# A change to a kernel

A Trainium2 kernel in raw Bass. Each change is traced through the code before it is run; then its result is given, and at the end why.

## The inputs

From the reference program:

~~~python
D_MODEL = 1024
BATCH = 1
SEQ = 512
DEPTH = 1
EPS = 1e-6
D_FF = 4 * D_MODEL
M_HEADS = 4
M_DV = D_MODEL // 8
M_DQK = M_DV // 2
M_CONV = 5
M_CHUNK = 128
A_HEADS = 4
A_NOPE = D_MODEL // 8
A_ROPE = D_MODEL // 16
A_DV = D_MODEL // 8
A_DH = A_NOPE + A_ROPE
Q_LORA = D_MODEL // 4
KV_LORA = D_MODEL // 8
ROPE_THETA = 10000.0
Q_BLOCK = 128
M_QK_W = M_HEADS * M_DQK
M_V_W = M_HEADS * M_DV
N_GATES = 4 * M_HEADS
D_MIX = M_HEADS * M_DV + A_HEADS * A_DV
IN_WIDTHS = (M_QK_W, M_QK_W, M_V_W, M_V_W, N_GATES, Q_LORA, KV_LORA, A_ROPE)
D_IN = M_QK_W * 2 + M_V_W * 2 + N_GATES + Q_LORA + KV_LORA + A_ROPE
ATTN_HEADS = 4
QK_DIM = 64
V_DIM = 2 * QK_DIM
ATTN_WIDTH = ATTN_HEADS * V_DIM
ROPE_DIM = QK_DIM // 4
ROPE_THETA_2 = 500000.0
HYENA_WIDTH = D_MODEL // 2
HYENA_ORDER = 2
FILTER_BANDS = 16
FILTER_EMB = 2 * FILTER_BANDS + 1
FILTER_HIDDEN = 64
DECAY_TARGET = 1e-2
FAST_DECAY_PCT = 0.3
SLOW_DECAY_PCT = 1.5
Q_COLS = ATTN_HEADS * 2 * QK_DIM
V_COLS = ATTN_WIDTH
def setup_inputs(seed=0):
    out = dict(first_inputs(seed))
    for name, value in second_inputs(seed + 1).items():
        if name != "x":
            out[name + "_2"] = value
    return out
def setup_inputs(seed=0):
    import zlib
    import numpy as np
    out = dict(_drawn_inputs(seed))
    spreads = {}
    factors = {'g_mix_norm': 3.462,
     'conv_b': 24.017,
     'g_mlstm_out': 5.836,
     'g_cq': 8.0,
     'g_ckv': 8.0,
     'g_q': 8.0,
     'g_k': 8.0,
     'g_ffn_norm': 2.9,
     'norm1_g_2': 6.399,
     'short_conv_b_2': 8.0,
     'q_norm_g_2': 8.0,
     'k_norm_g_2': 23.219,
     'lambda_q1_2': 42.627,
     'lambda_k1_2': 23.628,
     'lambda_q2_2': 7.674,
     'lambda_k2_2': 200.0,
     'subln_g_2': 200.0,
     'filt_b1_2': 8.0,
     'filt_b2_2': 8.0,
     'filt_b3_2': 8.0,
     'filt_freq_2': 8.0,
     'norm2_g_2': 15.886}
    for name, (base, spread) in spreads.items():
        noise = np.random.default_rng([zlib.crc32(name.encode()), seed]).standard_normal(out[name].shape)
        drawn = base * np.exp(spread * noise) if base else spread * noise
        out[name] = __import__('jax').numpy.asarray(drawn.astype(out[name].dtype))
    for name, factor in factors.items():
        out[name] = (out[name] * factor).astype(out[name].dtype)
    return out
~~~

## The kernel

This version passes the check below. Parts that the changes do not touch are left out, as marked.

~~~python
import collections
import itertools
from contextlib import ExitStack
import numpy as np
import concourse.bass as bass
from concourse import mybir
# ... lines 7 to 12 stand in the diff
P = 128
EPS = 1e-6
CHUNK = 2048
SMALL = [
    ("ident", 128), ("mfw", 128), ("mbw", 128), ("iota", 64),
    ("gmix", 8), ("gcq", 2), ("gckv", 1), ("gffn", 8), ("n1", 8), ("n2", 8),
# ... lines 19 to 29 left out
class Line:
# ... lines 31 to 33 left out
    def step(self, *key):
        self.n += 1
        if key:
            self.at[key] = (self.name, self.n)
        return self.sems[self.name], 1
    def also(self, *key):
        self.at[key] = (self.name, self.n)
    def wait_ge(self, *key):
        if not self.final and key not in self.at:
            return
        name, v = self.at[key]
        if v > self.passed.get(name, 0):
            self.e.wait_ge(self.sems[name], v)
            self.passed[name] = v
    def own(self):
        if self.n > self.passed.get(self.name, 0):
            self.e.wait_ge(self.sems[self.name], self.n)
            self.passed[self.name] = self.n
    def mark(self, what):
        self.at[what, self.name] = (self.name, self.n)
    def wait_ge_all(self, what, but=""):
        for name in ("pe", "dve", "act", "pool"):
            if name != but:
                self.wait_ge(what, name)
def view(v, *shape):
    k = "abcde"[:len(shape)]
    return v.rearrange("p (" + " ".join(k) + ") -> p " + " ".join(k),
                       **{x: y for x, y in zip(k[:-1], shape[:-1])})
class Tile:
    def __init__(self, src, shape, lo):
        self.src, self.shape, self.lo = src, shape, lo
# ... lines 65 to 76 left out
NS, NB = 6, 3
class Weights:
    def __init__(self, I):
# ... lines 80 to 97 left out
        self.router = [Tile(I["w_router"], [P, 256], None)]
        self.ex = {(k, e): expert_tiles(I[k][0], e) for e in range(16) for k in ("w_gate", "w_up", "w_down")}
# ... lines 100 to 104 left out
        t += self.out2[0] + self.out2[1] + self.router + self.ex["w_gate", 0]
# ... lines 106 to 115 left out
    def place(self):
        held = [self.filt[0], self.fout[0], self.tabF[0], self.tabI[0]]
        freed = [x for x in self.all if x not in held]
        freed.insert(freed.index(self.ff2[1][1][-1]) + 1, held[0])
        i = freed.index(self.qkv2[0][1]) + 1
        freed[i:i] = held[1:]
        slots, highs = [(s, None) for s in range(3)], [(h, None) for h in range(2)]
        split = [x for x in freed if x.lo]
        queue = split[:]
        for x in (x for x in self.all if x.lo):
            while not highs:
                y = queue.pop(0)
                highs.append((y.high, y))
                if y is self.o[1]:
                    highs.append((2, None))
            x.high, x.high_before = highs.pop(0)
            if x.high_before:
                x.high_after = ("used", x.high_before.n)
            elif x.high == 2:
                self.opened, x.high_after = x, ("mm", "bo", 15)
        last = split[-NB:]
        for x in self.all:
            while not slots:
                y = freed.pop(0)
                used = ("used", y.n)
                slots.append((y.slot, used))
                if y is self.o[1]:
                    slots += [(s, ("mm", "qR", 3)) for s in range(3, NS)]
                if y in last:
                    slots.append((NS + y.high, used))
                if y is self.out2[1][1]:
                    slots += [(NS + NB + k, used) for k in (0, 1, 3, 4, 5)]
                if y is self.router[0]:
                    slots.append((NS + NB + 2, ("router rows",)))
            x.slot, x.before = slots.pop(0)
    def follow(self, x):
        return [y for y in self.all if y.high_before is x]
def program(nc, I, out, at, final):
    ctx = ExitStack()
    with ctx:
        def sb(name, shape, dt=F):
# ... lines 157 to 165 left out
        st = sb("st", [P, 512])
        base = (nc.sbuf_base + 127) // 128 * 128
        LW = (nc.sbuf_usable_end - base) // 4
        names = itertools.count()
        def place(off, n, shape=None, dt=F):
            assert off + n <= LW, (off + n, LW)
            v = nc.alloc_sbuf_tensor_at(f"m{next(names)}", [P, n], dt, offset=base + 4 * off)[:, :]
            return v if shape is None else view(v, *shape)
        top = [0]
        def A(n, shape=None, dt=F):
            o = top[0]
            top[0] += (n + 7) // 8 * 8
            return place(o, n, shape, dt)
        banks = [ctx.enter_context(nc.psum_tensor(f"bank{i}", [P, 512], F)) for i in range(8)]
        def sm(name, a=0, b=None, rows=P):
            o, c = SOFF[name]
            return small[0:rows, o + a:o + (c if b is None else b)]
        ident = sm("ident")
# ... lines 184 to 190 left out
        LW8 = LW // 8 * 8
        BASE = (NS + NB) * CHUNK
        mark_e = BASE + 12288
# ... lines 194 to 209 left out
        top[0] = BASE
        yT = A(4096, (8, 512))
        CK = A(1792, (4, 448))
        mark_b1 = top[0]
        pad = A(1032)
        pad4 = view(pad, 2, 516)
# ... lines 216 to 221 left out
        mark_u = top[0]
        u1 = (A(4096, (8, 512), R), A(4096, (8, 512), R))
        xn1 = place(mark_b1, 4096, (4, 1024))
        C1, C2, T1, T2 = (cols[:, 512 * i:512 * i + 512] for i in range(4))
        R6 = view(rows, 6, 512)
# ... lines 227 to 231 left out
        TP = view(yT[:, 6:8, :].rearrange("p a b -> p (a b)")[:, 0:768], 6, 128)
        posf = st[:, 56:60]
        wk = view(rows[:, 0:2048], 8, 4, 64)
        top[0] = mark_u
        EP = [A(512), A(512), pad[:, 0:512], pad[:, 512:1024]]
        CS = A(1548, (3, 4, 129))
        num0 = top[0]
        NUM = A(4128, (8, 4, 129))
        H = A(2048, (16, 128))
        H2 = view(rows[:, 0:2048], 16, 128)
        Q = place(3 * CHUNK, 3072, (4, 4, 192))
        KK = place(3 * CHUNK + 3072, 3072, (4, 4, 192))
        VV = place((NS + 2) * CHUNK, 2048, (4, 512))
        cT = [yT[:, k, :] for k in (4, 5, 7)]
        junk = yT[:, 7, 0:192]
        kg, kgt, qt = view(yT[:, 5, 0:256], 4, 64), view(yT[:, 4, :], 4, 4, 32), view(yT[:, 4, :], 4, 4, 32)
        QT = place(mark_b1, 2048, (4, 512))
        KT = place(mark_b1 + 2048, 2048, (4, 512))
        QR = place(mark_b1 + 4096, 1024, (2, 512))
        KR = kt.rearrange("p a b -> p (a b)").rearrange("p (a b) -> p a b", a=2)
        five = [place(mark_u + 512 * i, 512) for i in range(5)]
        PP, PT = five[0:3], [five[3], five[4], rows[:, 2048:2560]]
        assert mark_u + 2560 <= num0
        KKn = KK.rearrange("p i h d -> p (i h) d")[:, :, 0:128]
        Qf = Q.rearrange("p i h d -> p i (h d)")
        dn = view(st[:, 128:160], 8, 4)
        C1v = C1.rearrange("p (c q) -> p q c", q=P)
        cosv, sinv = view(TP[:, 1, :], 4, 32), view(TP[:, 2, :], 4, 32)
# ... lines 260 to 265 left out
        yh = (place(num0, 4096, (8, 512), R), place(mark_b1 + 5144, 4096, (8, 512), R))
        top[0] = BASE
        u2 = (A(4096, (8, 512), R), A(4096, (8, 512), R))
        sqX = place(top[0] + 4096, 4096, (4, 1024))
        HF = (A(8192, (16, 512), R), A(8192, (16, 512), R))
        rr = st[:, 448:452]
        hid0 = top[0] + 1040
        rl = [A(512), place(hid0 + 1024, 512), place(hid0 + 1536, 512)]
        hid = [place(hid0, 512), place(hid0 + 512, 512)]
        tmpS = place(hid0 + 1024, 1024)
        fw, layer = w.filt[0].raw, (64, 64, P)
        xn3 = place(BASE + 4096, 4096, (4, 1024))
        top[0] = BASE
        u3 = (A(4096, (8, 512), R), A(4096, (8, 512), R))
        mark_b2 = top[0] + 2048
# ... lines 281 to 286 left out
        assert top[0] == hid0
# ... lines 288 to 291 left out
        top[0] = mark_b2
# ... lines 293 to 302 left out
        top[0] = mark_b2 + 2048
        gt0 = place(mark_b2, 2048, (4, 512))
        oyh = (A(4096, (8, 512), R), A(4096, (8, 512), R))
        mg = (place(mark_b2 - 2048, 4096, (8, 512), R), A(4096, (8, 512), R))
        gates = (gt0, A(2048, (4, 512)))
# ... lines 308 to 331 stand in the diff
            s = line(e, "sp")
            for i in range(4):
                e.dma_start(X[:, i, :], I["x"][0, i * P:(i + 1) * P, :]).then_inc(sems[f"in_x{i}"], 16)
                at["x", i] = (f"in_x{i}", 16)
# ... lines 336 to 338 left out
            for x in w.all:
                if x is w.out2[1][0]:
                    s.wait_ge("used", w.br[3][1].n)
                    e.dma_start(n2r, I["n2row"]).then_inc(sems["in_n2"], 16)
                    at["n2r",] = ("in_n2", 16)
                if x.before == ("router rows",):
                    s.wait_ge("ulf", 3)
# ... lines 346 to 355 left out
        ps = {}
        def tensor(e):
            p = line(e, "pe")
            holder, turn = [None] * 8, collections.Counter()
            def take(*key, of=tuple(range(8))):
                b = of[turn[of] % len(of)]
                turn[of] += 1
                if holder[b]:
                    p.wait_ge("ev", *holder[b])
                holder[b] = key
                ps[key] = banks[b]
                return banks[b]
# ... lines 368 to 371 left out
            def flip(o, a):
                k = a.shape[0]
                return e.transpose(o, a, ident[0:k, 0:k])
            def flip4(o, src):
                for i in range(4):
                    r = flip(o[:, i * P:(i + 1) * P], src(i))
                return r
            def norm_turn(N, xn, rows=None):
                bs = [take("nT", N, k) for k in range(8)]
                for i in range(4):
# ... lines 382 to 386 left out
                    for k in range(8):
                        r = flip(bs[k][:, i * P:(i + 1) * P], xn[:, i, k * P:(k + 1) * P])
                        if i == 3:
                            r.then_inc(*p.step("T", N, k))
            def ft_tile(key, x, j0, u, N, fresh=False):
                m = x.shape[2] // P
# ... lines 393 to 435 left out
            p.wait_ge("ident")
# ... lines 437 to 449 left out
            for k in range(3):
# ... lines 451 to 453 left out
                flip4(b, lambda i: CK[:, i, k * P:(k + 1) * P]).then_inc(*p.step("mm", "cT", k))
# ... lines 455 to 475 left out
            for z, T in (("1", T1), ("2", T2)):
                b = take("colT", z)
                p.wait_ge("T" + z, "dve")
                p.wait_ge("T" + z, "act")
                flip4(b, lambda c: T[:, c * P:(c + 1) * P]).then_inc(*p.step("mm", "colT", z))
# ... lines 481 to 534 left out
            rest = tuple((turn[ring] + k) % 8 for k in range(1, 5))
# ... lines 536 to 556 left out
            def turn_head(name, h):
# ... lines 558 to 564 left out
                if name[1] == "T":
                    flip4(b, lambda i: src[:, i, h, 0:128]).then_inc(*p.step("mm", name, h))
                else:
                    flip4(b[0:64, :], lambda i: src[:, i, h, 128:192]).then_inc(*p.step("mm", name, h))
            for name, h in turned_heads[0]:
                turn_head(name, h)
            for s in range(21):
# ... lines 572 to 589 left out
                if 0 <= s - 3 < 16:
# ... lines 591 to 593 left out
                    flip4(b, lambda k: PP[n % 3][:, k * P:(k + 1) * P]).then_inc(*p.step("mm", "pt", n))
# ... lines 595 to 605 left out
                if 14 <= s < 18:
# ... lines 607 to 609 left out
                    flip4(b, lambda i: H[:, 4 * h + i, :]).then_inc(*p.step("mm", "yt", h))
# ... lines 611 to 664 left out
            for od in range(2):
# ... lines 666 to 671 left out
                for i in range(4):
# ... lines 673 to 676 left out
                    flip4(b, lambda c: zg[:, c, 256 * j + q:256 * j + q + 255:2]).then_inc(*p.step("mm", "zt", od, i))
# ... lines 678 to 709 left out
            for x in range(2):
                for h in range(4):
                    b = take("qk2", x, h)
                    p.wait_ge("qkn", x)
                    flip4(b, lambda i: QK2[:, x, i, h * P:(h + 1) * P]).then_inc(*p.step("mm", "qk2", x, h))
# ... lines 715 to 730 left out
            for s in range(21):
                if s < 16:
                    h, i = s // 4, s % 4
                    for m in range(2):
                        o = 64 * m
                        b = take("s2", s, m, of=five_banks)
# ... lines 737 to 740 left out
                if 0 <= s - 3 < 16:
                    n = s - 3
                    b = take("at", n, of=five_banks)
                    p.wait_ge("an", n)
                    flip4(b, lambda k: EE[2 * (n % 3)][:, k * P:(k + 1) * P]).then_inc(*p.step("mm", "at", n))
                if s >= 5:
                    n = s - 5
                    h, i = n // 4, n % 4
                    b = ps["bo2", h] if i else take("bo2", h, of=two)
# ... lines 750 to 761 left out
            for h in range(4):
                b = take("ot", h)
                p.wait_ge("O4n")
                flip4(b, lambda q: O4[:, h, q * P:(q + 1) * P]).then_inc(*p.step("mm", "ot", h))
# ... lines 766 to 789 left out
            norm_turn("n2", xn4)
            x, b = w.router[0], take("lg")
            p.wait_ge("w", x.n)
            for k in range(8):
                q = k % 4
                p.wait_ge("u", "n2", k)
# ... lines 796 to 800 left out
            for i in range(4):
                r = e.matmul(b[:, i * 16:(i + 1) * 16], AR[:, i * P:(i + 1) * P], sm("sel"), start=True, stop=True)
            r.then_inc(*p.step("mm", "lgT"))
            b = take("afT")
            p.wait_ge("af")
            for i in range(4):
                r = flip(b[0:16, i * P:(i + 1) * P], AF0[:, i, :])
            r.then_inc(*p.step("mm", "afT"))
            b = take("po")
            for _ in range(12):
                e.matmul(b[:, :], ident, small[:, 0:512], start=True, stop=True)
            p.wait_ge("rank")
            for i in range(4):
                r = flip(b[:, i * 16:(i + 1) * 16], WR[0:16, i * P:(i + 1) * P])
            r.then_inc(*p.step("mm", "po"))
            p.mark("router")
# ... lines 817 to 828 stand in the diff
                b = take(name, ex, of=acc) if s == 0 else ps[name, ex]
                p.wait_ge("w", x.n)
                for c in range(2):
                    for n in range(2):
                        r = e.matmul(b[64 * n:64 * n + 64, :], act(2 * s + c), x.raw[:, c, n * 512:(n + 1) * 512],
                                     start=2 * s + c == 0, stop=2 * s + c == 7)
# ... lines 835 to 841 stand in the diff
                o2 = O2[ex % 2].rearrange("p i a b -> p i (a b)")
# ... lines 843 to 855 stand in the diff
                    es = (ex,) if ex >= 14 else (ex - 1, ex)
                    for y in es:
                        p.wait_ge("el", y)
                        p.wait_ge("ev", "o2T", y)
# ... lines 860 to 866 left out
            def fold(ex):
                for z, name in enumerate(("gate", "up")):
                    b = take("fo", ex, z, of=side)
                    p.wait_ge("ev", name, ex)
                    flip4(b, lambda c: GU[:, z, c * P:(c + 1) * P]).then_inc(*p.step("mm", "fo", ex, z))
            gather(0, 0)
            for s in range(4):
                if s < 3:
                    gather(0, s + 1)
                chunk("gate", 0, s, tokens(0, s))
            for kind in ("turn", "weigh"):
                fill((kind, 0, 0))
            for ex in range(16):
                left = fills(ex)
# ... lines 881 to 887 stand in the diff
                    for s in range(4):
                        if s == 2:
                            fold(ex)
                        chunk("gate", ex + 1, s, tokens(ex + 1, s))
                        if left:
                            fill(left.pop(0))
                if ex == 14:
                    for s in range(4):
                        chunk("up", 15, s, tokens(15, s))
# ... lines 897 to 899 left out
                for s in range(4):
                    chunk("down", ex, s, lambda k: HS[ex % 2][:, k, :])
# ... lines 902 to 914 left out
        def scalar(e):
# ... lines 916 to 918 left out
            def copy(o, i, *key):
                e.copy(o, i).then_inc(*a.step(*key))
            def round_halves(x):
# ... lines 922 to 926 left out
                for q in range(2):
                    s = half(x, q)
                    copy(x.h[:, s], x.raw[:, s], "hi", x.n, q)
# ... lines 930 to 948 left out
            def norm_out(N, hi, *keys):
                for k in keys:
                    a.wait_ge_all(k, but="pool")
                a.wait_ge("small")
                for k in range(8):
                    a.wait_ge("T", N, k)
                    act(hi[:, k, :], ps["nT", N, k][:, :], ACT.Copy, "uhi", N, k, scale=sm(N, k, k + 1))
            def evac(o, *key, part=lambda b: b[:, :]):
                a.wait_ge("mm", *key)
                copy(o, part(ps[key]), "ev", *key)
            e.dma_start(small[:, 0:P], I["small"][:, 0:P]).then_inc(sems["in_ident"], 16)
            at["ident",] = ("in_ident", 16)
# ... lines 961 to 973 left out
            def gate_rows():
                a.wait_ge("zero")
                a.wait_ge("mm", "gates")
                act(GB, ps["gates",][:, :], ACT.Identity, "ev", "gates", bias=sm("bg"))
# ... lines 978 to 1266 left out
            for z, name in enumerate(("q2", "k2", "v2")):
                if z:
                    after(w.qkv2[z][0])
                for i in range(4):
                    if z == 1 and i % 2 == 0:
                        evac(QK2[:, z, i, :], name, i)
                    elif z == 2:
                        evac(V2[:, i, :], name, i)
# ... lines 1275 to 1280 left out
            for x in range(2):
                for h in (1, 3):
                    evac(qkT2[:, x, h, :], "qk2", x, h)
            a.mark("qk2")
            a.wait_ge_all("qk2")
            for s in range(22):
# ... lines 1287 to 1296 left out
                if s == 9:
                    a.wait_ge("mm", "gt", 0, 0, 1)
                    copy(gt0[:, 0, :], ps["gr",][:, :], "ev", "gr")
                if 0 <= s - 4 < 16:
# ... lines 1301 to 1303 left out
                    evac(AT[n % 2], "at", n)
                    if n % 4 == 3:
                        k = n // 4
                        copy(oyh[0][:, 4 + k, :], hyT[:, k, :], "oyhi", 4 + k)
                if s >= 6 and (s - 6) % 4 == 3:
                    h = (s - 6) // 4
                    a.wait_ge("mm", "bo2", 4 * h + 3)
                    copy(O4[:, h, :], ps["bo2", h][:, :], "ev", "bo2", h)
# ... lines 1312 to 1329 left out
            for h in range(4):
                a.wait_ge("mm", "ot", h)
                act(oyh[0][:, h, :], ps["ot", h][:, :], ACT.Copy, "oyhi", h, scale=sm("subln"))
            a.wait_ge_all("ot")
            for jp in range(4):
# ... lines 1335 to 1342 left out
                for jj in range(2):
# ... lines 1344 to 1347 left out
                    copy(mg[0][:, j, :], tmpG[0], "mghi", j)
# ... lines 1349 to 1351 left out
            for n in range(2):
                after(w.out2[n][0])
                if n:
                    a.wait_ge("branch", "pe")
                    left_squares("n2", ("X3",), xn4)
                    for i in range(4):
                        a.wait_ge("X3", i, 1)
                        right_squares("n2", i, xn4)
                after(w.out2[n][1])
            a.mark("out2")
            a.wait_ge_all("out2", but="pool")
            for k in range(0, 8, 2):
                a.wait_ge("T", "n2", k)
                act(u4[:, k, :], ps["nT", "n2", k][:, :], ACT.Copy, "u", "n2", k, scale=sm("n2", k, k + 1))
                a.also("ev", "nT", "n2", k)
            act(st[:, 440:444], sm("nz"), ACT.Exp)
# ... lines 1368 to 1380 stand in the diff
                a.wait_ge("chunk", "gate", ex, 3)
                copy(GU[:, 0, :], ps["gate", ex][:, :], "ev", "gate", ex)
            def fill(task):
                kind, ex, i = task
                if kind == "turn":
# ... lines 1386 to 1389 left out
                    evac(OT[ex % 4], "o2T", ex)
            def fold(ex):
                if ex > 1:
                    a.wait_ge("chunk", "down", ex - 2, 3)
                a.wait_ge("mm", "fo", ex, 0)
                act(HS[ex % 2].rearrange("p (h c) t -> p c h t", h=2), view(ps["fo", ex, 0][:, :], 4, 2, 64), ACT.Silu,
                    "ev", "fo", ex, 0)
            for s in range(4):
                gather(0, s)
            fill(("turn", 0, 0))
            gate_out(0)
            for ex in range(16):
# ... lines 1402 to 1408 stand in the diff
                    for s in range(4):
                        if s == 2:
                            fold(ex)
                        if left:
# ... lines 1413 to 1421 left out
                a.wait_ge("chunk", "down", ex, 3)
                a.wait_ge("ev", "gc", ex)
                act(EH[ex % 2], ps["down", ex][:, :], ACT.Copy, "eh", ex, scale=gc[:, ex:ex + 1])
        def vector(e):
            v = line(e, "dve")
            def tt(o, x, y, op, *key):
                e.tensor_tensor(o, x, y, op).then_inc(*v.step(*key))
# ... lines 1429 to 1435 left out
            def red(o, x, op, *key, neg=False):
                e.tensor_reduce(o, x, AX, op, negate=neg).then_inc(*v.step(*key))
            def recip(o, x, *key):
                e.reciprocal(o, x).then_inc(*v.step(*key))
            def copy(o, x, *key):
                e.tensor_copy(o, x).then_inc(*v.step(*key))
            def fill_with(o, c, *key):
                e.memset(o, c).then_inc(*v.step(*key))
            def evac(o, *key, part=lambda b: b[:, :]):
                v.wait_ge("mm", *key)
                copy(o, part(ps[key]), "ev", *key)
# ... lines 1447 to 1456 left out
            def mean_square(off, n, width, *key, scale=1.0):
                c = st[:, off:off + n]
                ts(c, c, scale ** -2 / width, EPS * scale ** -2, ALU.mult, ALU.add, *key)
# ... lines 1460 to 1470 left out
            def norm_halves(N, i, xn):
                c = st[:, i:i + 1]
                v.wait_ge("sq", N, i)
                ts(c, c, 1.0 / 1024, st[:, 432 + i:433 + i], ALU.mult, ALU.add, "ms", N, i)
# ... lines 1475 to 1478 left out
            def norm_out(N, u, *keys):
                for k in keys:
                    v.wait_ge_all(k, but="pool")
                for k in range(8):
                    v.wait_ge("uhi", N, k)
                    stt(u[1][:, k, :], ps["nT", N, k][:, :], sm(N, k, k + 1), u[0][:, k, :].bitcast(F),
                        ALU.mult, ALU.subtract, "u", N, k)
                    v.also("ev", "nT", N, k)
            def turns(dst, a, kk, shift, *key):
                v.own()
                ts(kk, a, 1.0 / (2 * np.pi), shift / (2 * np.pi), ALU.mult, ALU.add)
                v.own()
                ts(kk, kk, 12582912.0, None, ALU.add, None)
                v.own()
                ts(kk, kk, -12582912.0, None, ALU.add, None)
                v.own()
                stt(dst, kk, -6.28125, a, ALU.mult, ALU.add)
                v.own()
                stt(dst, kk, -(2 * np.pi - 6.28125), dst, ALU.mult, ALU.add)
                v.own()
                if shift:
                    ts(dst, dst, float(shift), None, ALU.add, None)
# ... lines 1501 to 1547 left out
            def gate_rows():
# ... lines 1549 to 1561 left out
                for c in range(4):
                    cs = slice(c * 128, (c + 1) * 128)
                    e.tensor_tensor_scan(GB[0:36, cs], ones[0:36, :], LFr[0:36, cs], 0.0,
                                         ALU.mult, ALU.add).then_inc(*v.step())
# ... lines 1566 to 1984 left out
            for z, name in enumerate(("q2", "k2")):
                if z:
                    after(w.qkv2[z][0])
                if z:
                    for i in (1, 3):
                        evac(QK2[:, z, i, :], name, i)
                after(w.qkv2[z][1])
                Z3 = view(QK2[:, z].rearrange("p a b -> p (a b)"), 32, 64)
                Z4 = view(QK2[:, z].rearrange("p a b -> p (a b)"), 4, 8, 64)
                T3 = view(tmpQ, 32, 64)
# ... lines 1995 to 2001 left out
                red(rs, T3, ALU.add)
# ... lines 2003 to 2007 left out
                tt(Z3, Z3, rs.unsqueeze(2).to_broadcast([P, 32, 64]), ALU.mult)
                v.own()
                tt(Z3, Z3, sm("kn" if z else "qn").unsqueeze(1).to_broadcast([P, 32, 64]), ALU.mult)
                for i in range(4):
                    rt = [view(tmpQ[:, 256 * i + 64 * k:256 * i + 64 * k + 64], 8, 8) for k in range(4)]
                    rot(Z4[:, i, :, 0:8], Z4[:, i, :, 8:16], sm("cos2", 8 * i, 8 * i + 8).unsqueeze(1).to_broadcast([P, 8, 8]),
                        sm("sin2", 8 * i, 8 * i + 8).unsqueeze(1).to_broadcast([P, 8, 8]), *rt, "qkn", z)
            for x in w.qkv2[2]:
                after(x)
            for x in range(2):
                for h in (0, 2):
                    evac(qkT2[:, x, h, :], "qk2", x, h)
            v.mark("qk2")
            for s in range(18):
                if 0 <= s - 1 < 16:
                    n = s - 1
                    for m in range(2):
                        so = 273 + 4 * (2 * (n % 3) + m)
                        v.wait_ge("mm", "s2", n, m)
                        red(st[:, so:so + 1], ps["s2", n, m][:, :], ALU.max, "mx2", n, m, neg=True)
# ... lines 2028 to 2049 left out
            Ov = view(O4.rearrange("p h d -> p (h d)"), 16, 128)
            tt(Ov, Ov, st[:, 304:320].unsqueeze(2).to_broadcast([P, 16, 128]), ALU.mult, "O4n")
            for h in range(4):
                v.wait_ge("oyhi", h)
                stt(oyh[1][:, h, :], ps["ot", h][:, :], sm("subln"), oyh[0][:, h, :].bitcast(F), ALU.mult, ALU.subtract,
# ... lines 2055 to 2058 left out
            for jp in range(4):
# ... lines 2060 to 2062 left out
                for jj in range(2):
# ... lines 2064 to 2071 left out
                    tt(tmpG[0], tmpG[0], tmpG[1], ALU.add, "merged", j)
# ... lines 2073 to 2077 left out
            for n in range(2):
                after(w.out2[n][0])
                if n:
                    left_means("n2")
                for i in range(4):
                    add_rows(("out2", n), ("X3",), n, i)
                    if n:
                        norm_halves("n2", i, xn4)
# ... lines 2086 to 2091 stand in the diff
                v.also("ev", "nT", "n2", k)
            v.wait_ge("mm", "lg")
            copy(AR[:, :], ps["lg",][:, :], "ev", "lg")
            lg = view(ps["lgT",][:, 0:64], 4, 16)
            v.wait_ge("mm", "lgT")
            red(st[:, 320:324], lg, ALU.max)
            v.own()
            tt(AF0, lg, st[:, 320:324].unsqueeze(2).to_broadcast([P, 4, 16]), ALU.subtract, "af0")
            v.also("ev", "lgT")
            v.wait_ge("af1")
            red(st[:, 324:328], AF0, ALU.add)
# ... lines 2103 to 2105 left out
            tt(AF0, AF0, st[:, 324:328].unsqueeze(2).to_broadcast([P, 4, 16]), ALU.mult, "af")
            v.wait_ge("mm", "afT")
            copy(AR[0:16, :], ps["afT",][0:16, :], "ev", "afT")
            for r in range(8):
                src = WR if r else AR
                v.own()
                e.max(m8[0:16, 8 * r:8 * r + 8], src[0:16, :]).then_inc(*v.step())
                v.own()
                e.match_replace(WR[0:16, :], m8[0:16, 8 * r:8 * r + 8], src[0:16, :], -1.0).then_inc(*v.step())
# ... lines 2115 to 2135 stand in the diff
                tt(O2[ex % 2], sm("iota").unsqueeze(1).unsqueeze(1).to_broadcast([P, 4, 2, 64]),
# ... lines 2137 to 2146 stand in the diff
                v.wait_ge("chunk", "up", ex, 3)
                copy(GU[:, 1, :], ps["up", ex][:, :], "ev", "up", ex)
# ... lines 2149 to 2155 stand in the diff
                        d = X[:, i, n * 512:(n + 1) * 512]
                        if ex > 1:
                            v.wait_ge("X4", i, n)
                        tt(d, ps["sc", ex, i, n][:, :], d, ALU.add, "ev", "sc", ex, i, n)
                        v.also("X4", i, n)
            def fold(ex):
                hs = HS[ex % 2].rearrange("p (h c) t -> p c h t", h=2)
                v.wait_ge("mm", "fo", ex, 1)
                v.wait_ge("ev", "fo", ex, 0)
                tt(hs, view(ps["fo", ex, 1][:, :], 4, 2, 64), hs, ALU.mult, "ev", "fo", ex, 1)
                v.also("hs", ex)
# ... lines 2167 to 2184 stand in the diff
                    up_out(ex)
                    for s in range(4):
                        if s == 2:
                            fold(ex)
                        if left:
# ... lines 2190 to 2200 left out
                stt(EL[ex % 2], ps["down", ex][:, :], gc[:, ex:ex + 1], EH[ex % 2].bitcast(F), ALU.mult, ALU.subtract, "el", ex)
# ... lines 2202 to 2204 left out
        def gpsimd(e):
            g = line(e, "pool")
            def sub(o, x, y, *key):
                e.tensor_tensor(o, x, y, ALU.subtract).then_inc(*g.step(*key))
            def rest_halves(x):
                if x.lo:
                    for q in range(2):
                        if x.lo[q] == "g":
                            s = half(x, q)
                            g.wait_ge("hi", x.n, q)
                            sub(x.l[:, s], x.raw[:, s], x.h[:, s].bitcast(F), "lo", x.n, q)
# ... lines 2216 to 2234 left out
            e.tensor_tensor(KKn, KKn, st[:, 32:48].unsqueeze(2).to_broadcast([P, 16, 128]), ALU.mult).then_inc(*g.step("kn"))
            Hv = view(H.rearrange("p a b -> p (a b)"), 4, 4, 128)
            g.wait_ge("H", 0)
            g.wait_ge("H", 1)
            e.tensor_tensor(H, H, H2, ALU.add).then_inc(*g.step())
# ... lines 2240 to 2242 left out
            e.tensor_tensor(H, H, st[:, 160:176].unsqueeze(2).to_broadcast([P, 16, 128]), ALU.mult).then_inc(*g.step())
# ... lines 2244 to 2258 left out
            for t, x in enumerate(w.hy):
                after(x)
                for i in ((0,), (1, 2), (3,), ())[t]:
                    g.wait_ge("ev", "flt", 0, i, 1)
                    sub(FS[:, 1, i, :], ZS[:, 1, i, :], ZS[:, 0, i, :], "fs", 0, i, "s")
# ... lines 2264 to 2271 left out
            for k in (4, 6):
                g.wait_ge("oyhi", k)
                sub(oyh[1][:, k, :], hyT[:, k - 4, :], oyh[0][:, k, :].bitcast(F), "oyh", k)
            after(*w.gt[0][0])
            g.mark("branch")
            for jp in range(4):
                if jp:
                    after(*w.gt[jp][0])
                after(*w.gt[jp][1], *w.br[jp])
            g.mark("out2")
            after(*w.out2[0], *w.out2[1])
            g.wait_ge_all("out2")
# ... lines 2284 to 2290 stand in the diff
        def _(e):
            sync(e)
        @block.tensor
        def _(e):
            tensor(e)
        @block.scalar
        def _(e):
            scalar(e)
        @block.vector
        def _(e):
            vector(e)
        @block.gpsimd
        def _(e):
            gpsimd(e)
def small_operands(inp):
    f = np.float32
    a = np.zeros((P, NSMALL), f)
    def put(name, v, rows=P):
        o, c = SOFF[name]
        v = np.asarray(v, f)
        a[0:rows, o:o + c] = v.reshape(v.shape[0], -1)[0:rows] if v.ndim > 1 else np.broadcast_to(v, (rows, c))
    def colsof(v):
        return np.asarray(v).reshape(-1, P).T
    i = np.arange(P)
    put("ident", np.eye(P))
    put("mfw", np.where(i[:, None] <= i[None, :], 0.0, -1e30))
    put("mbw", np.where(i[:, None] >= i[None, :], 0.0, -1e30))
    put("iota", np.arange(1, 65))
    put("sel", i[:, None] % 32 == np.arange(16)[None, :])
    for n, k in (("gmix", "g_mix_norm"), ("gcq", "g_cq"), ("gckv", "g_ckv"), ("gffn", "g_ffn_norm"),
                 ("n1", "norm1_g_2"), ("n2", "norm2_g_2"), ("convb", "conv_b"), ("subln", "subln_g_2"),
# ... lines 2322 to 2344 left out
    put("tneg", (-(tp.astype(f) / f(511))).T)
    put("nz", (tp > 0).astype(f).T)
# ... lines 2347 to 2363 left out
def filter_operands(inp):
# ... lines 2365 to 2369 left out
    a[0:33, 0:512] = np.concatenate([(tp / f(511))[:, None], np.cos(ang), -np.sin(ang)], 1).T
# ... lines 2371 to 2374 left out
def operands(inp):
# ... lines 2376 to 2379 left out
    r["pos"] = np.ascontiguousarray(inp["positions"].reshape(4, P).T)
# ... lines 2381 to 2401 left out
        I = {name[3:]: nc.dram_tensor(name, a.shape, mybir.dt.from_np(a.dtype), kind="ExternalInput").ap()
             for name, a in arrays.items()}
# ... lines 2404 to 2407 left out
~~~

## The check

Each version is built for the chip and then run in the instruction-level simulator with its race detector on. The run must end, and the outputs must be finite and agree with the reference within bounds. A version can fail by a data race, a semaphore race, a deadlock, NaN or inf, wrong values, a read of memory that it has not written, or a refusal by the build. The simulator fills memory that was never written with NaN and refuses most reads of bytes that still belong to an earlier tile.

## Change 1, to the kernel above

~~~diff
--- before.py
+++ after.py
@@ -7,6 +7,7 @@
 from concourse.alu_op_type import AluOpType as ALU
 F = mybir.dt.float32
 R = mybir.dt.float32r
+B = mybir.dt.bfloat16
 I32 = mybir.dt.int32
 ACT = mybir.ActivationFunctionType
 AX = mybir.AxisListType.X
@@ -308,24 +309,42 @@
         tmpG = [A(512) for _ in range(2)]
         xn4 = place(BASE, 4096, (4, 1024))
         n2r = place(BASE + 12288, 1024)
-        uR = place(BASE + 4096, 4096, (4, 1024))
+        row2 = place(BASE + 6144, 2048, (2, 1024))
+        UF = (xn4[:, 0, :], xn4[:, 1, :], row2[:, 0, :], row2[:, 1, :])
+        UR = (xn4[:, 0, :], xn4[:, 1, :], xn4[:, 0, :], xn4[:, 1, :])
+        U1 = place(BASE + 4096, 4096, (4, 1024), B)
+        U23 = place(LW8 - 3 * CHUNK - 2048, 4096, (4, 1024), B), place(BASE + 6144, 4096, (4, 1024), B)
+        UP = [U1[:, i, :] for i in range(4)], [U23[0][:, 0, :], U23[0][:, 1, :], U23[1][:, 0, :], U23[1][:, 2, :]], \
+            [U23[0][:, 2, :], U23[0][:, 3, :], U23[1][:, 1, :], U23[1][:, 3, :]]
         top[0] = mark_e + 1024
         u4 = A(4096, (8, 512))
-        AF0 = A(64, (4, 16))
+        AF0 = view(st[:, 448:512], 4, 16)
         AR, WR, MK = (A(512) for _ in range(3))
         m8 = A(64)
+        assert top[0] <= mark_e + 6784
+        AF3 = place(mark_e + 6784, 192, (4, 16, 3), B)
+        identb = place(mark_e + 6880, 128, None, B)
+        ON = place(mark_e + 7040, 512)
+        assert mark_e + 7552 <= LW8 - 3 * CHUNK - 2048
         top[0] = mark_e
-        OH = A(1024, (4, 4, 64))
+        def half_words(n, shape):
+            o = top[0]
+            top[0] += n // 2
+            return place(o, n, shape, B)
+        OH = half_words(1024, (4, 4, 64))
         EH = [A(512, dt=R) for _ in range(2)]
         EL = [A(512, dt=R) for _ in range(2)]
-        O2 = [A(512, (4, 2, 64)) for _ in range(2)]
+        O2 = [half_words(512, (4, 2, 64)) for _ in range(2)]
         OT = [A(512, dt=R) for _ in range(4)]
-        AF, PO = A(64, (4, 16)), A(64, (4, 16))
+        PO = A(64, (4, 16))
         gc = A(16)
-        HS = [A(512, (8, 64)) for _ in range(2)]
+        HS = [A(512, (8, 64)), view(ON, 8, 64)]
         XI = place(BASE, 2048, (8, 4, 64))
         GU = A(1024, (2, 512))
-        assert top[0] <= LW8 - 3 * CHUNK
+        assert top[0] <= mark_e + 6784
+        groups = {0: 2, 2: 2, 4: 4, 8: 4, 12: 4}
+        def group_of(ex):
+            return max(g for g in groups if g <= ex)
         def line(e, name):
             return Line(e, name, sems, at, final)
         def sync(e):
@@ -817,12 +836,15 @@
             acc, side = (0, 1, 2), (3, 4, 5, 6, 7)
             def gather(e0, s):
                 p.wait_ge("pick", e0)
-                b, x0 = take("ga", e0, s, of=side), e0 % 4
+                b, x0, n = take("ga", e0, s, of=side), e0 % 4, groups[e0]
                 for d in (2 * s, 2 * s + 1):
-                    for i in range(4):
-                        p.wait_ge("ulf", i)
-                        r = e.matmul(b[:, (d % 2) * P:(d % 2 + 1) * P], uR[:, i, d * P:(d + 1) * P],
-                                     OH[:, i, x0:x0 + 2, :].rearrange("p x s -> p (x s)"), start=i == 0, stop=i == 3)
+                    o = b[:, (d % 2) * n * 64:(d % 2 + 1) * n * 64]
+                    for z in range(3):
+                        for i in range(4):
+                            p.wait_ge("part", z, i)
+                            r = e.matmul(o, UP[z][i][:, d * P:(d + 1) * P],
+                                         OH[:, i, x0:x0 + n, :].rearrange("p x s -> p (x s)"),
+                                         start=z == 0 and i == 0, stop=z == 2 and i == 3)
                 r.then_inc(*p.step("mm", "ga", e0, s))
             def chunk(name, ex, s, act):
                 x = w.ex["w_" + name, ex][s]
@@ -835,7 +857,7 @@
                 r.then_inc(*p.step("chunk", name, ex, s))
                 p.also("used", x.n)
             def tokens(ex, s):
-                p.wait_ge("ev", "ga", ex // 2 * 2, s)
+                p.wait_ge("ev", "ga", group_of(ex), s)
                 return lambda k: XI[:, k, ex % 4, :]
             def fill(task):
                 kind, ex, i = task
@@ -843,13 +865,17 @@
                 if kind == "turn":
                     b = take("o2T", ex, of=side)
                     p.wait_ge("o2", ex)
-                    flip4(b, lambda k: o2[:, k, :]).then_inc(*p.step("mm", "o2T", ex))
+                    p.wait_ge("identb")
+                    for k in range(4):
+                        r = e.matmul(b[:, k * P:(k + 1) * P], o2[:, k, :], identb[:, :], start=True, stop=True)
+                    r.then_inc(*p.step("mm", "o2T", ex))
                 elif kind == "weigh":
                     b = take("gc", ex, of=side)
                     p.wait_ge("o2", ex)
-                    p.wait_ge("af2")
+                    for z in range(3):
+                        p.wait_ge("af", z)
                     for k in range(4):
-                        r = e.matmul(b[:, 0:1], o2[:, k, :], AF[:, k, ex:ex + 1], start=k == 0, stop=k == 3)
+                        r = e.matmul(b[:, 0:3], o2[:, k, :], AF3[:, k, ex, :], start=k == 0, stop=k == 3)
                     r.then_inc(*p.step("mm", "gc", ex))
                 else:
                     bs = [take("sc", ex, i, n, of=side) for n in range(2)]
@@ -881,7 +907,7 @@
                 if ex < 15:
                     for s in range(4):
                         chunk("up", ex, s, tokens(ex, s))
-                        if ex % 2:
+                        if ex + 1 in groups:
                             gather(ex + 1, s)
                         elif left:
                             fill(left.pop(0))
@@ -1368,13 +1394,25 @@
             a.wait_ge("af0")
             act(AF0, AF0, ACT.Exp, "af1")
             a.mark("router")
-            a.wait_ge_all("router")
+            copy(identb[:, :], ident, "identb")
+            for i in range(4):
+                a.wait_ge("ulf", i)
+                copy(UP[0][i], UF[i], "part", 0, i)
+            a.wait_ge("af")
+            copy(AF3[:, :, :, 0], AF0, "af", 0)
+            for i in range(4):
+                a.wait_ge("rest", i)
+                copy(UP[1][i], UR[i], "part", 1, i)
+            a.wait_ge("afr")
+            copy(AF3[:, :, :, 1], AF0, "af", 1)
+            a.wait_ge_all("router", but="pool")
             def gather(e0, s):
                 if s % 2 == 0:
+                    x0, n = e0 % 4, groups[e0]
                     if e0 > 3:
-                        a.wait_ge("chunk", "up", e0 - 3, 3)
-                    evac(XI[:, 2 * s:2 * s + 2, e0 % 4:e0 % 4 + 2, :], "ga", e0, s,
-                         part=lambda b: view(b[:, 0:256], 2, 2, 64))
+                        a.wait_ge("chunk", "up", e0 - 1, s)
+                    evac(XI[:, 2 * s:2 * s + 2, x0:x0 + n, :], "ga", e0, s,
+                         part=lambda b: view(b[:, 0:128 * n], 2, n, 64))
             def gate_out(ex):
                 if ex:
                     a.wait_ge("mm", "fo", ex - 1, 0)
@@ -1402,7 +1440,7 @@
                 left = fills(ex)
                 if ex < 15:
                     for s in range(4):
-                        if ex % 2:
+                        if ex + 1 in groups:
                             gather(ex + 1, s)
                         elif left:
                             fill(left.pop(0))
@@ -2086,6 +2124,7 @@
                 after(w.out2[n][1])
             v.mark("out2")
             v.wait_ge_all("out2", but="pool")
+            fill_with(ON[0:16, :], 1.0)
             for k in range(1, 8, 2):
                 v.wait_ge("T", "n2", k)
                 ts(u4[:, k, :], ps["nT", "n2", k][:, :], sm("n2", k, k + 1), None, ALU.mult, None, "u", "n2", k)
@@ -2115,21 +2154,21 @@
             v.own()
             tt(MK[0:16, :], WR[0:16, :], AR[0:16, :], ALU.not_equal)
             v.own()
-            fill_with(AR[0:16, :], 1.0)
-            v.own()
-            e.tensor_tensor_scan(WR[0:16, :], AR[0:16, :], MK[0:16, :], 0.0, ALU.mult, ALU.add).then_inc(*v.step())
+            e.tensor_tensor_scan(WR[0:16, :], ON[0:16, :], MK[0:16, :], 0.0, ALU.mult, ALU.add).then_inc(*v.step())
             v.own()
             tt(WR[0:16, :], WR[0:16, :], MK[0:16, :], ALU.mult, "rank")
             v.wait_ge("mm", "po")
             v.mark("router")
-            v.wait_ge_all("router")
+            v.wait_ge_all("router", but="pool")
+            v.wait_ge("ulf", 3)
             copy(PO, view(ps["po",][:, 0:64], 4, 16), "ev", "po")
             v.own()
             def pick(e0):
+                x0, n = e0 % 4, groups[e0]
                 if e0 > 3:
-                    v.wait_ge("mm", "ga", e0 - 4, 3)
-                tt(OH[:, :, e0 % 4:e0 % 4 + 2, :], sm("iota").unsqueeze(1).unsqueeze(1).to_broadcast([P, 4, 2, 64]),
-                   PO[:, :, e0:e0 + 2].unsqueeze(3).to_broadcast([P, 4, 2, 64]), ALU.is_equal, "pick", e0)
+                    v.wait_ge("mm", "ga", group_of(e0 - 1), 3)
+                tt(OH[:, :, x0:x0 + n, :], sm("iota").unsqueeze(1).unsqueeze(1).to_broadcast([P, 4, n, 64]),
+                   PO[:, :, e0:e0 + n].unsqueeze(3).to_broadcast([P, 4, n, 64]), ALU.is_equal, "pick", e0)
             def spread(ex):
                 if ex > 1:
                     v.wait_ge("mm", "gc", ex - 2)
@@ -2137,10 +2176,11 @@
                    PO[:, :, ex].unsqueeze(2).unsqueeze(3).to_broadcast([P, 4, 2, 64]), ALU.is_equal, "o2", ex)
             def gather(e0, s):
                 if s % 2:
+                    x0, n = e0 % 4, groups[e0]
                     if e0 > 3:
-                        v.wait_ge("chunk", "up", e0 - 3, 3)
-                    evac(XI[:, 2 * s:2 * s + 2, e0 % 4:e0 % 4 + 2, :], "ga", e0, s,
-                         part=lambda b: view(b[:, 0:256], 2, 2, 64))
+                        v.wait_ge("chunk", "up", e0 - 1, s)
+                    evac(XI[:, 2 * s:2 * s + 2, x0:x0 + n, :], "ga", e0, s,
+                         part=lambda b: view(b[:, 0:128 * n], 2, n, 64))
             def up_out(ex):
                 if ex:
                     v.wait_ge("mm", "fo", ex - 1, 1)
@@ -2149,7 +2189,8 @@
             def fill(task):
                 kind, ex, i = task
                 if kind == "weigh":
-                    evac(gc[:, ex:ex + 1], "gc", ex, part=lambda b: b[:, 0:1])
+                    v.wait_ge("mm", "gc", ex)
+                    red(gc[:, ex:ex + 1], ps["gc", ex][:, 0:3], ALU.add, "ev", "gc", ex)
                 elif kind == "scatter":
                     v.wait_ge("mm", "sc", ex, i)
                     for n in range(2):
@@ -2167,18 +2208,17 @@
             pick(0)
             for s in range(4):
                 gather(0, s)
-            copy(AF, AF0, "af2")
             spread(0)
             fill(("weigh", 0, 0))
             for ex in range(16):
                 left = fills(ex)
                 if ex < 15:
                     spread(ex + 1)
-                if ex % 2 == 0 and ex < 14:
+                if ex + 2 in groups:
                     pick(ex + 2)
                 if ex < 15:
                     for s in range(4):
-                        if ex % 2:
+                        if ex + 1 in groups:
                             gather(ex + 1, s)
                         elif left:
                             fill(left.pop(0))
@@ -2284,7 +2324,20 @@
             g.wait_ge("n2r")
             for i in range(4):
                 g.wait_ge("xn", "n2", i)
-                e.tensor_tensor(uR[:, i, :], xn4[:, i, :], n2r, ALU.mult).then_inc(*g.step("ulf", i))
+                e.tensor_tensor(UF[i], xn4[:, i, :], n2r, ALU.mult).then_inc(*g.step("ulf", i))
+            for i in range(0, 4, 2):
+                for k in (i, i + 1):
+                    g.wait_ge("part", 0, k)
+                    g.own()
+                    sub(UR[k], UF[k], UP[0][k], "rest", k)
+                for k in (i, i + 1):
+                    g.wait_ge("part", 1, k)
+                    sub(UP[2][k], UR[k], UP[1][k], "part", 2, k)
+            g.wait_ge("af", 0)
+            g.wait_ge("mm", "afT")
+            sub(AF0, AF0, AF3[:, :, :, 0], "afr")
+            g.wait_ge("af", 1)
+            sub(AF3[:, :, :, 2], AF0, AF3[:, :, :, 1], "af", 2)
             g.mark("router")
         block = ctx.enter_context(nc.Block())
         @block.sync
~~~

### Trace

1. Hunks in order.
- `B` is bfloat16.
- Layout: `uR` is replaced by the fp32 views `UF`, `UR`, `row2` and the bf16 parts `U1`, `U23`, `UP`. `AF0` moves to `st[:, 448:512]`. `AF3`, `identb` and `ON` are new, `OH` and `O2` become bf16, `HS[1]` aliases `ON`, and `groups` is added.
- TensorE `gather`: 12 bf16 matmuls per `d`, waits on `"part"`, width `n*64`.
- `tokens` uses `group_of`.
- TensorE `turn` is a matmul against `identb`; `weigh` writes 3 columns from `AF3`.
- TensorE loop test becomes `ex + 1 in groups`.
- ScalarE: `identb`, parts 0 and 1, `AF3` columns 0 and 1, router wait without pool, new gather wait.
- ScalarE loop test.
- VectorE: memset of `ON`.
- VectorE: scan on `ON`, router wait without pool, wait on `"ulf", 3`, `pick` by group.
- VectorE `gather`, then `weigh` by `red`, removal of `"af2"`, loop tests.
- GpSimd: `UF`, `UR`, part 2, the `AF0` rest, `AF3` column 2.

2. Offsets, in words from BASE. With CHUNK 2048, `mark_e` = 12288. `place` multiplies `off` by 4 and counts `n` in elements, so 4096 bf16 take 2048 words.
- `xn4` 0–4096, `U1` 4096–6144, `row2` and `U23[1]` both 6144–8192, `XI` 0–2048, `n2r` 12288–13312.
- From `mark_e`, router phase: `u4` 1024–5120, `AR`/`WR`/`MK` to 6656, `m8` to 6720, under 6784.
- `AF3` 6784–6880, `identb` 6880–6944, `ON` 7040–7552.
- Expert phase: `OH` 0–512, `EH` to 1536, `EL` to 2560, `O2` to 3072, `OT` to 5120, `PO` to 5184, `gc` to 5200, `HS[0]` to 5712, `GU` to 6736.
Both asserts against 6784 hold. The assert against `LW8` cannot be summed, since the value of `LW` is not printed.

3. Do the parts inside `row2` overwrite live input? `UF[2]` is 6144–7168 and `UF[3]` is 7168–8192. `UP[1][2]` and `UP[2][2]` are rows 0 and 1 of `U23[1]` (6144–7168). `UP[1][3]` and `UP[2][3]` are rows 2 and 3 (7168–8192).
ScalarE writes `UP[1][2]` after `a.wait_ge("rest", 2)`. That step read `UF[2]` and itself waited on `"part", 0, 2`, the ScalarE read of `UF[2]`. `UP[2][2]` waits on `"part", 1, 2`. Row 3 has the same chain, so every fp32 read precedes the bf16 overwrite.

4. Reuse of `UR`. `UR[2]` is `xn4[:, 0, :]`, last read by `sub(UP[2][0], ...)` on GpSimd and by ScalarE's `"part", 1, 0`. The write for k=2 follows `g.own()` and the earlier `g.wait_ge("part", 1, 0)`. For k=3, `g.own()` again drains GpSimd, and `"part", 1, 1` was already awaited. The read of `UR[k]` in the part 2 subtraction is ordered through `"part", 1, k`, which waited on `"rest", k`. No gap here.

5. In-place `UF[0] = xn4[:, 0, :] * n2r` against TensorE's `norm_turn("n2", xn4)`, which transposes `xn4`. GpSimd runs `g.wait_ge_all("out2")` before it. No `p.mark("out2")` is printed, so whether that mark follows the transposes lies in lines left out and stays undecided. On ScalarE, `left_squares` and `right_squares` on `xn4` precede `a.mark("out2")`.

6. `XI` over `xn4` rows 0 and 1. Its first write waits on `"mm", "ga", 0, s`, whose matmuls waited on `"part", 2, 3`, the last GpSimd read of those rows. ScalarE's reads end at `"part", 1, 3`, also awaited. That orders it.

7. `OH` over `n2r`. GpSimd is the reader, and `v.wait_ge("ulf", 3)` replaces the dropped pool router wait before `pick(0)`. `EH[0]` (512–1024) is written after a `"chunk", "down"` wait, later than the gathers. Covered.

8. `ON`. `fill_with(ON[0:16, :], 1.0)` follows `v.wait_ge_all("out2", but="pool")`, and many `v.own()` calls separate it from the scan. Does GpSimd still use 7040–7552 at that time? Its last earlier work is the low halves of the `out2` weights in slot tiles, so the printed lines show no conflict. `HS[1]` is written at `fold(1)`, after `a.wait_ge_all("router", but="pool")`, whose VectorE mark follows the scan.

9. `AF0` and `AF3`.
- ScalarE: `copy(AF3[..., 0], AF0)` after `"af"`.
- GpSimd: the rest subtraction waits on `"af", 0` and on `"mm", "afT"`, TensorE's last read of `AF0`.
- ScalarE: column 1 is written after `"afr"`.
- GpSimd: column 2 is written after `"af", 1`.
- TensorE: `weigh` waits on all three.
The keys `("af",)` and `("af", 0)` are distinct. `rr = st[:, 448:452]` belongs to the earlier `HF` phase, and its users are left out. `identb` is read after `p.wait_ge("identb")`.

10. Circular waits in the split. ScalarE `part 0` needs `ulf`, and GpSimd `rest 0,1` needs `part 0`. GpSimd `part 2,0` needs ScalarE `part 1,0`, which sits behind `"af"` from VectorE. `"af"` needs only `"af1"`, issued earlier on ScalarE. ScalarE `rest 2` needs GpSimd past `part 1,1`, which ScalarE has already issued. `"afr"` needs `afT`, which waits only on `"af"`. The chain resolves.

11. Gather by hand. For e0=0, n=2: `o` is columns 0:128 and 128:256. For e0=4, n=4: 0:256 and 256:512, one bank. The moving operand is 256 columns, and both operands are bf16. The Trainium skill, "PSUM — Partial Sum Buffer", states that a first matmul clears the bits of the whole bank but not its data. The second `d` group starts after the first has finished, so its sum stays readable. `turn` uses four single matmuls, and `weigh` accumulates 3 columns from one start. Three bf16 parts carry about 24 mantissa bits, and the one-hot values 0 and 1 are exact.

12. `XI` rewrite. Gathers occur at ex = 1, 3, 7, 11 for e0 = 2, 4, 8, 12.
- e0=2 writes slots 2:4 for the first time, so it needs no wait.
- e0=4 at step s overwrites `XI[:, 2s:2s+2, 0:4]`, read by `act(2*s+c)` in the gate and up chunks of experts 0–3.
- `"chunk", "up", 3, s` is the last of those reads, and matmuls complete in program order, so that wait covers them all.
- e0=12 waits on `up 11, s` in the same way.
TensorE issues that chunk just before `gather`, so no cycle forms. `tokens(4, s)` waits on `"ev", "ga", 4, s`, and expert 15 maps to group 12.

13. `OH` rewrite. `pick` runs at ex = 0, 2, 6, 10. `pick(4)` overwrites slots 0:4 after `"mm", "ga", 2, 3`, which completes after gather 0. `pick(12)` waits on group 8. `pick(2)` writes slots 2:4, disjoint from gather 0's read.

14. `fills`. Odd experts 5, 9 and 13 now take fills in the up loop, and experts 1, 3, 7 and 11 do not. The same test stands on all three engines, so the sequences match. `gc` is reduced from PSUM under `"ev", "gc", ex`, the key the bank holder and ScalarE wait on.

15. Forecast. No printed line produces a fault that is certain. The open points are the TensorE `out2` mark of step 5 and the `LW8` assert, both resting on omitted lines. The riskiest new access is the bf16 write of `UP[1][2]` over `UF[2]`, closed by `a.wait_ge("rest", i)`. The version is expected to pass, and a race on `xn4` is the likeliest alternative.

Verdict before the run: it passes the check (chance of passing: 66 in 100).

### Result

The version failed with a data race.

~~~text
RaceCondition: Single-core race (core 0)
WRITE(m90_139) without proper synchronization with prior op READ(m90_139) which is PE instruction #4393, but this WRITE is only synchronized with PE instructions through #4392.
Prior Instruction I-5705 :  PE Matmult wait:S[dve]>=853 out=[dt.float32@bank4_set:[[512, 128], [1, 128]]] in=[dt.float32@small_set:[[1974, 128], [1, 128]], dt.float32@m90_139_set:[[4096, 128], [1, 128]]] start_tensor_calc=True stop_tensor_calc=True is_transpose=True tile_size=(128, 128) tile_position=(0, 0) 
Current Instruction I-11820 :  PL TensorTensor wait:S[in_n2]>=16 out=[dt.float32@m90_139_set:[[4096, 128], [1, 1024]]] in=[dt.float32@m90_139_set:[[4096, 128], [1, 1024]], dt.float32@m91_140_set:[[1024, 128], [1, 1024]]] op=AluOpType.mult  update:S[pool]++1
~~~

## Trying a fix

Step 5 left this open: PE #4393 is a `norm_turn("n2", xn4)` transpose reading m90_139, and I-11820 is GpSimd's in-place `UF[i]` product, ordered only through #4392. The write needs `("T", "n2", 7)`, signalled by the last transpose; earlier transposes complete before it.

~~~diff
--- before.py
+++ after.py
@@ -2323,4 +2323,5 @@
             g.wait_ge_all("out2")
             g.wait_ge("n2r")
+            g.wait_ge("T", "n2", 7)
             for i in range(4):
                 g.wait_ge("xn", "n2", i)
~~~

The step for `("T", "n2", 7)` sits on row 3's last transpose, so every read of `xn4` by `norm_turn` precedes the first in-place product and the later `UR` and `XI` writes. The transposes need only `"xn"` and free banks, not `"ulf"`, so no printed cycle arises. No space changes. A hidden second fault, in the omitted users of `st[:, 448:512]` or of the new region of `U23`, remains the main risk. Chance of passing: 80 in 100.

The patched version passed the check.

The run confirms that the wait on `("T", "n2", 7)` removes the reported race; the patched version was not run on a chip. The patch cures the fault and keeps the whole change. It orders somewhat more than the race needs: rows 2 and 3, whose products go to `row2`, also wait for the transposes. "The write needs `("T", "n2", 7)`" was too strong: only rows 0 and 1 are overwritten, and `("T", "n2", 0)`, on row 3's first transpose, already comes after every transpose of those rows. "The transposes need only `"xn"` and free banks" was a guess, since part of `norm_turn` is left out.

## Why change 1 failed

By the message's rule, a write must be synchronised with earlier reads by another engine. `"xn"` releases readers of the row and says nothing about TensorE having read it. Before the change the product went to `uR` at BASE+4096. The Trainium skill, "Trainium Architecture — The Big Picture", states that engines synchronise only through semaphores, so a chip could transpose values already multiplied by `n2r` (not run).

The trace in hindsight. Step 5 named the exact pair, then said "whether that mark follows the transposes lies in lines left out and stays undecided". Step 15 kept that point open and named a race on `xn4` as the likeliest alternative, yet forecast a pass. The message decides the point: GpSimd's waits reach only PE #4392, so the `"out2"` mark does not cover the transposes.

The printed code pointed the other way. In `norm_out`, ScalarE runs `wait_ge_all(k, but="pool")` and still waits separately on `"T", N, k`, and the `n2` code repeats this after `a.wait_ge_all("out2", but="pool")`. The completion signal of the transposes is therefore `"T", "n2", k`, and GpSimd's printed loop lacked it. In the kernel before the change GpSimd's printed lines only read `xn4`, so no wait of GpSimd's had needed to cover those reads. A new write with no visible covering wait should have ranked first.

Step 5 also checked the squares, which the message does not name. Step 15's "riskiest new access" was not where the fault lay. The patched version passed with one added wait, so this check found no second fault behind the first.

To carry over. When a change makes an operation write bytes that other engines read, as an in-place form does, list every such reader and find what orders the write after each read: a wait on the reader's own completion key, or on a step that itself comes after that read. A wait on the producer alone does not close it, and a phase mark whose position is not known leaves it open.
